# A change to a kernel

A Trainium2 kernel in raw Bass for eight cores. Each change is traced through the code before it is run; then its result is given, and at the end why.

## The inputs

From the reference program:

~~~python
D_MODEL = 1024
BATCH = 16
SEQ = 2048
DEPTH = 1
DEC_BATCH = 16
DEC_SEQ = 4096
PAST_LEN = 128
N_HEADS = 8
QK_NOPE_DIM = 64
QK_ROPE_DIM = 32
QK_DIM = QK_NOPE_DIM + QK_ROPE_DIM
V_HEAD_DIM = 64
Q_LORA_RANK = 256
KV_LORA_RANK = 128
ATTN_WIDTH = N_HEADS * V_HEAD_DIM
ROPE_THETA = 10000.0
Q_BLOCK = 128
LRU_WIDTH = D_MODEL
LRU_BLOCKS = 8
LRU_BLOCK_DIM = LRU_WIDTH // LRU_BLOCKS
CONV_WIDTH = 4
LRU_C = 8.0
N_DIRECTIONS = 2
D_FF = 2816
FFN_RESIDUAL = 0.5
N_SUBLAYERS = 3
EPS = 1e-6
SPLIT_POINTS = (
    Q_LORA_RANK,
    Q_LORA_RANK + KV_LORA_RANK,
    Q_LORA_RANK + KV_LORA_RANK + QK_ROPE_DIM,
    Q_LORA_RANK + KV_LORA_RANK + QK_ROPE_DIM + LRU_WIDTH,
    Q_LORA_RANK + KV_LORA_RANK + QK_ROPE_DIM + 2 * LRU_WIDTH,
    Q_LORA_RANK + KV_LORA_RANK + QK_ROPE_DIM + 2 * LRU_WIDTH + D_MODEL,
)
COMBINED_WIDTH = Q_LORA_RANK + KV_LORA_RANK + QK_ROPE_DIM + 2 * LRU_WIDTH + 2 * D_MODEL
kernel_name = "hybrid_mla_rglru_macaron_encoder"
def setup_inputs(seed: int = 0) -> dict:
    key = jax.random.key(seed)
    ks = jax.random.split(key, 32)
    f32 = jnp.float32
    def normal(k, shape, scale):
        return jax.random.normal(k, shape, f32) * scale
    u = jax.random.uniform(ks[24], (DEPTH, N_DIRECTIONS, LRU_WIDTH), f32, minval=0.9, maxval=0.999)
    a_base = u ** (1.0 / LRU_C)
    lru_lambda = jnp.log(a_base) - jnp.log1p(-a_base)
    return {
        "x_prompt": normal(ks[0], (BATCH, SEQ, D_MODEL), 1.0),
        "x_sample": normal(ks[1], (DEC_BATCH, DEC_SEQ, D_MODEL), 1.0),
        "c_prompt": normal(ks[2], (BATCH, D_MODEL), 1.0),
        "c_sample": normal(ks[3], (DEC_BATCH, D_MODEL), 1.0),
        "w_ada": normal(ks[4], (DEPTH, D_MODEL, N_SUBLAYERS * 3 * D_MODEL), 0.5 * D_MODEL ** -0.5),
        "b_ada": normal(ks[5], (DEPTH, N_SUBLAYERS * 3 * D_MODEL), 0.02),
        "g_pre": 1.0 + normal(ks[6], (DEPTH, N_SUBLAYERS, D_MODEL), 0.05),
        "g_post": 1.0 + normal(ks[7], (DEPTH, N_SUBLAYERS, D_MODEL), 0.05),
        "w_ffn1_gu": normal(ks[8], (DEPTH, D_MODEL, 2 * D_FF), D_MODEL ** -0.5),
        "w_ffn1_down": normal(ks[9], (DEPTH, D_FF, D_MODEL), D_FF ** -0.5),
        "w_in": normal(ks[10], (DEPTH, D_MODEL, COMBINED_WIDTH), D_MODEL ** -0.5),
        "g_q_norm": 1.0 + normal(ks[11], (DEPTH, Q_LORA_RANK), 0.05),
        "g_kv_norm": 1.0 + normal(ks[12], (DEPTH, KV_LORA_RANK), 0.05),
        "w_q_b": normal(ks[13], (DEPTH, Q_LORA_RANK, N_HEADS * QK_DIM), Q_LORA_RANK ** -0.5),
        "w_kv_b": normal(ks[14], (DEPTH, KV_LORA_RANK, N_HEADS * (QK_NOPE_DIM + V_HEAD_DIM)), KV_LORA_RANK ** -0.5),
        "w_attn_o": normal(ks[15], (DEPTH, ATTN_WIDTH, D_MODEL), ATTN_WIDTH ** -0.5),
        "conv_w": normal(ks[16], (DEPTH, CONV_WIDTH, LRU_WIDTH), CONV_WIDTH ** -0.5),
        "conv_b": normal(ks[17], (DEPTH, LRU_WIDTH), 0.02),
        "lru_w_a": normal(ks[18], (DEPTH, N_DIRECTIONS, LRU_BLOCKS, LRU_BLOCK_DIM, LRU_BLOCK_DIM), LRU_BLOCK_DIM ** -0.5),
        "lru_b_a": normal(ks[19], (DEPTH, N_DIRECTIONS, LRU_WIDTH), 0.1),
        "lru_w_i": normal(ks[20], (DEPTH, N_DIRECTIONS, LRU_BLOCKS, LRU_BLOCK_DIM, LRU_BLOCK_DIM), LRU_BLOCK_DIM ** -0.5),
        "lru_b_i": normal(ks[21], (DEPTH, N_DIRECTIONS, LRU_WIDTH), 0.1),
        "lru_lambda": lru_lambda,
        "w_lru_o": normal(ks[22], (DEPTH, LRU_WIDTH, D_MODEL), LRU_WIDTH ** -0.5),
        "w_out": normal(ks[23], (DEPTH, D_MODEL, D_MODEL), D_MODEL ** -0.5),
        "w_ffn2_gu": normal(ks[25], (DEPTH, D_MODEL, 2 * D_FF), D_MODEL ** -0.5),
        "w_ffn2_down": normal(ks[26], (DEPTH, D_FF, D_MODEL), D_FF ** -0.5),
    }
~~~

## The kernel

This version passes the check below. Parts that the changes do not touch are left out, as marked.

~~~python
import contextlib
import collections
import numpy as np
import concourse.bass as bass
import concourse.mybir as mybir
from concourse.bass_utils import run_bass_kernel_spmd
from concourse.ap import AP
F32, BF16 = mybir.dt.float32, mybir.dt.bfloat16
AF = mybir.ActivationFunctionType
ALU = mybir.AluOpType
D = 1024
T = 512
DFF = 2816
NH = 8
NOC_FF = DFF // 128
EPS = 1e-6
N_CORES = 8
BIG = 1e18
T_MM = 0.24
T_SEM = 0.15
class _Op:
    __slots__ = ("eng", "fn", "deps", "dma_waits", "signal", "count", "dma_key", "dma_count", "waits",
                 "seq", "t_end", "t_start")
    def __init__(self, eng, fn, dma_key):
        self.eng = eng
        self.fn = fn
        self.deps = []
        self.dma_waits = []
        self.signal = False
# ... lines 30 to 36 left out
class Prog:
# ... lines 38 to 62 left out
    def add(self, eng, fn, r=(), w=(), dma_key=None):
# ... lines 64 to 95 left out
    def flush(self):
# ... lines 97 to 102 left out
        for op in ops:
            wd = self.waited[op.eng]
            need = {}
            for d in op.deps:
                s = self.esem[d.eng]
# ... lines 108 to 125 left out
        def emit_stream(engname, eng):
            for op in by_eng[engname]:
                for s, cnt in op.waits:
                    eng.wait_ge(s, cnt)
                ins = op.fn(eng)
                if op.dma_key is not None:
                    ins.then_inc(dsem[op.dma_key], 16)
                elif op.signal:
                    ins.then_inc(esem[op.eng], 1)
            wd = waited[engname]
            for s, cnt in finals:
                if wd.get(s.name, 0) < cnt:
                    wd[s.name] = cnt
                    eng.wait_ge(s, cnt)
# ... lines 140 to 155 left out
class Req:
    __slots__ = ("eng", "fn", "r", "w", "dur", "dma_key", "prio", "tbl", "nbytes", "ready", "co", "n")
    def __init__(self, eng, fn, r, w, dur, dma_key=None, tbl=None, nbytes=0, prio=None):
        self.eng = eng
        self.fn = fn
        self.r = list(r)
        self.w = list(w) + [k for k in self.r if isinstance(k, tuple) and k[0] == "ps" and k not in w]
        self.dur = dur
        self.dma_key = dma_key
        self.tbl = tbl
        self.nbytes = nbytes
        self.prio = prio
        self.ready = 0.0
        self.co = None
        self.n = 0
# ... lines 171 to 173 left out
        self.bufs = bufs
# ... lines 175 to 183 left out
class Sched:
# ... lines 185 to 196 left out
    def spawn(self, gen, prio, name):
        self.live += 1
        self.advance(Co(gen, prio, name), None)
    def signal(self, ev, n=1):
        c = self.events.get(ev, 0) + n
        self.events[ev] = c
        ws = self.event_wait.get(ev)
        if ws:
            go = [x for x in ws if x[1] <= c]
            self.event_wait[ev] = [x for x in ws if x[1] > c]
            for co, _ in go:
                self.advance(co, None)
# ... lines 209 to 232 left out
    def advance(self, co, value):
        while True:
# ... lines 235 to 240 left out
            if isinstance(q, Req):
# ... lines 242 to 245 left out
                pe_in = q.eng == "pe"
                for d in self.P.hazards(q.r, q.w):
                    e = d.t_end
                    if d.eng == q.eng:
                        if pe_in:
                            continue
                    elif d.dma_key is None:
                        e += T_SEM + (0.35 if pe_in else 0.0)
                    if e > t:
                        t = e
                if q.eng == "sp" and t > 0:
                    t += 0.5
                q.ready = t
# ... lines 259 to 288 left out
        bk = None
# ... lines 290 to 307 left out
    def run(self):
        P = self.P
        cache = {}
        while True:
# ... lines 312 to 319 left out
            self.pending[be].remove(q)
            dur = q.dur
            if be == "act" and q.tbl is not None and self.table not in self.TABLES[q.tbl]:
                self.table = self.TABLES[q.tbl][0]
                dur += 1.3
            if q.dma_key is not None:
                issue = 0.07 if be == "sp" else 0.6
                self.eng_free[be] = bs + issue
                self.dma_free = max(self.dma_free, bs) + q.nbytes / 200e3
                end = max(self.dma_free, bs + 2.0) + (0.5 if be == "sp" else 1.5)
                self.busy[be] += issue
            else:
                self.eng_free[be] = bs + dur
                self.busy[be] += dur
                end = bs + dur
            op = P.add(q.eng, q.fn, q.r, q.w, q.dma_key)
# ... lines 336 to 339 left out
        if self.live:
            for ev, ws in self.event_wait.items():
# ... lines 342 to 344 left out
def acq(pool, ticket=None, n=1):
    return ("acq", pool, ticket, n)
def need(ev, n=1):
    return ("need", ev, n)
U_UP = 8 * 256
U_DN = NOC_FF * 128
U_W = 2 * 8 * 128
U_M = 2 * 12 * 128
U_O = 2 * 8 * 128
U_LG = 4 * 128
N_W = 18
def _ffn_layout(w_gu, w_dn):
    wg = w_gu[:, :DFF].reshape(8, 128, NOC_FF, 128)
    wu = w_gu[:, DFF:].reshape(8, 128, NOC_FF, 128)
    gu = np.stack([wg, wu], axis=3)
    gu = gu.transpose(2, 1, 0, 3, 4)
    dn = w_dn.reshape(NOC_FF, 128, 8, 128).transpose(2, 1, 0, 3)
# ... lines 362 to 375 left out
    wq = np.concatenate([wqb[..., 0:64].reshape(2, 128, 512), wqb[..., 64:80].reshape(2, 128, 128),
                         wqb[..., 80:96].reshape(2, 128, 128)], axis=-1).transpose(1, 0, 2)
    parts["wq"] = np.ascontiguousarray(wq).ravel()
    wkv = inp["w_kv_b"][0].reshape(128, NH, 128)
# ... lines 380 to 423 left out
    first = ap2[:, 0:1]
# ... lines 425 to 433 left out
def build(seq_lens, order, wsize, woffs, coltile=True):
# ... lines 435 to 437 left out
    NS = len(seq_lens)
    SMAX = max(seq_lens)
# ... lines 440 to 443 left out
        for ti in range(S // T):
# ... lines 445 to 447 left out
        return nc.dram_tensor(name, list(shape), dt, kind="ExternalInput").ap()
    def dscr(name, shape, dt):
        return nc.dram_tensor(name, list(shape), dt, kind="Internal").ap()
# ... lines 451 to 472 left out
    V_d = [dscr("V%d" % s, [4, 128, S // 128, 128], BF16) for s, S in enumerate(seq_lens)]
# ... lines 474 to 482 left out
    with stack:
# ... lines 484 to 486 left out
        S_ = Sched(P)
        def sb(name, shape, dt):
            return stack.enter_context(nc.sbuf_tensor("sb_" + name, list(shape), dt))
        def mkpool(name, n, shape, dt):
            return Pool(name, [sb("%s%d" % (name, i), shape, dt) for i in range(n)])
        pp = [stack.enter_context(nc.psum_tensor("pp%d" % i, [128, 1024], F32)) for i in range(4)]
        PS = Pool("ps", pp)
        WS = mkpool("ws", 4, [128, U_M], BF16)
        HT = mkpool("ht", 2, [128, 8, T], BF16)
        FT = mkpool("ft", 2, [128, 8, T], F32)
        AC = mkpool("ac", 1, [128, NOC_FF, T], BF16)
        GP = mkpool("g", 4, [128, 1024], F32)
        HP = mkpool("h", 5, [128, 512], F32)
        BP = mkpool("b", 6, [128, 1024], BF16)
# ... lines 501 to 508 stand in the diff
        l_rr = sb("l_rr", [128, 1024], F32)
        l_ii = sb("l_ii", [128, 1024], F32)
        l_a2 = sb("l_a2", [128, 1024], F32)
        l_hf = sb("l_hf", [128, 1024], F32)
        l_wg = sb("l_wg", [128, 4, 128], BF16)
        l_st = sb("l_st", [128, 2], F32)
        ones_b = sb("ones_b", [128, 128], BF16)
        twos_b = sb("twos_b", [128, 128], BF16)
        modp = sb("modp", [128, 3, 3, NS, 8], F32)
# ... lines 518 to 528 left out
        wq_s = sb("wq_s", [128, 2, 768], BF16)
        wkv_s = sb("wkv_s", [128, 1024], BF16)
# ... lines 531 to 536 left out
        def bk(i, h):
            return ("ps", 2 * i + h)
        def rel(pool, *idx):
# ... lines 540 to 545 stand in the diff
            if bias is not None:
                kw["bias"] = bias
                np_ += 1
            if scale is not None:
                kw["scale"] = scale
                if not isinstance(scale, float):
                    np_ += 1
            tbl = {AF.Exp: "exp", AF.Tanh: "tanh", AF.Ln: "ln", AF.Sqrt: "sqrt", AF.Silu: "silu"}.get(func)
            dur = 0.19 + 0.09 * np_ + n / 1200.0
            return Req("act", lambda e: e.activation(out=out, in_=in_, func=func, **kw), r, w, dur, tbl=tbl)
        def cpy(eng, out, in_, r, w, n=512, fast=1.0):
            if eng == "act":
                return act(out, in_, AF.Identity, r, w, n)
            return Req(eng, lambda e: e.tensor_copy(out=out, in_=in_), r, w, 0.17 + n / 960.0 / fast)
        def tt(eng, out, in0, in1, op, r, w, n=512, fast=1.0):
            dur = 0.17 + n / 960.0 / fast if eng == "dve" else 0.3 + n / 430.0
            return Req(eng, lambda e: e.tensor_tensor(out=out, in0=in0, in1=in1, op=op), r, w, dur)
        def ts(eng, out, in0, s1, s2, op0, op1, r, w, n=512, fast=1.0):
            dur = 0.2 + n / 960.0 / fast if eng == "dve" else 0.3 + n / 600.0
            return Req(eng, lambda e: e.tensor_scalar(out=out, in0=in0, scalar1=s1, scalar2=s2, op0=op0, op1=op1),
                       r, w, dur)
# ... lines 567 to 569 left out
        def dma(out, in_, key, r, w, nbytes, q="sp", prio=None):
            return Req(q, lambda e: e.dma_start(out=out, in_=in_), r, w, 0.0, dma_key=key, nbytes=nbytes, prio=prio)
        def memset(eng, ap, val, w):
            return Req(eng, lambda e: e.memset(ap, val), (), w, 0.3)
        def gelem(pool, i):
            return (pool.name, i)
        def setup():
# ... lines 577 to 588 left out
            yield act(lam[:], lam[:], AF.Exp, ["lam"], ["lam"], 16, scale=-1.0)
            yield act(lam[:], lam[:], AF.Ln, ["lam", "one_c"], ["lam"], 16, bias=one_c[:, 0:1])
            yield ts("dve", nsp[:], lam[:], -8.0, None, ALU.mult, ALU.bypass, ["lam"], ["nsp"], 16)
# ... lines 592 to 598 stand in the diff
        def mods():
# ... lines 600 to 633 left out
        def consts():
            for name, dst, n in (("wq", wq_s[:].rearrange("p a n -> p (a n)"), 1536), ("wkv", wkv_s[:], 1024)):
                src, _ = wsrc(name, 0, n)
                yield dma(dst, src, "c_" + name, (), [name], 128 * n * 4, q="pool")
        UNIT = {"up1": ("up1", U_UP), "dn1": ("dn1", U_DN), "W": ("win", U_W), "M": ("wm", U_M), "O": ("wout", U_O),
                "up2": ("up2", U_UP), "dn2": ("dn2", U_DN)}
        seen_w = set()
        def wload(sub):
            for n, (kind, u) in enumerate(sub):
                name, usz = UNIT[kind]
                wi = yield acq(WS)
# ... lines 645 to 656 left out
        wq = collections.deque()
        wcount = [0]
        def next_w():
            wcount[0] += 1
# ... lines 661 to 669 stand in the diff
            rel(PS, sl)
            yield act(rt[:], rt[:], AF.Exp, [("h", out)], [("h", out)], 512, scale=-0.5)
        def accum(acc, bi):
# ... lines 673 to 675 left out
        def n0(a, ticket):
# ... lines 677 to 695 left out
            for p in range(4):
                gi = yield acq(GP)
                gt = GP.bufs[gi]
                yield dma(two(gt[:]), x_d[g][:, 2 * p:2 * p + 2, :], ("g", gi), (), [("g", gi)], 524288)
                yield tt("dve", two(gt[:]), two(gt[:]), bc2(HP.bufs[hi][:]), ALU.mult, [("g", gi), ("h", hi)], [("g", gi)], 1024)
                for k in range(2):
                    fc = 2 * p + k
                    yield act(HT.bufs[ht][:, fc, :], gt[:, k * 512:(k + 1) * 512], AF.Identity,
                              [("g", gi), ("modp", 0, 1), ("modp", 0, 0)], [("ht", ht, fc)], 512,
                              scale=modp[:, 0, 1, s, fc:fc + 1], bias=modp[:, 0, 0, s, fc:fc + 1])
                    S_.signal(("hT0", a, "k"))
                rel(GP, gi)
            rel(HP, hi)
        hts = {}
# ... lines 710 to 712 left out
        def norm_mid(job, ft, acc, j, eps, epsk, xsrc, xkey, xdst, dkey, jn, ticket, name):
# ... lines 714 to 745 left out
            for p in range(4):
                gi = yield acq(GP)
                gt = GP.bufs[gi]
                yield tt("dve", two(gt[:]), f[:, 2 * p:2 * p + 2, :], bc2(HP.bufs[hi][:]), ALU.mult,
                         [("ft", ft, p), ("h", hi)], [("g", gi)], 1024)
                for k in range(2):
                    fc = 2 * p + k
                    yield act(HT.bufs[ht][:, fc, :], gt[:, k * 512:(k + 1) * 512], AF.Identity,
                              [("g", gi), ("modp", jn, 1), ("modp", jn, 0)], [("ht", ht, fc)], 512,
                              scale=modp[:, jn, 1, s, fc:fc + 1], bias=modp[:, jn, 0, s, fc:fc + 1])
                    S_.signal((name, job, "k"))
                rel(GP, gi)
            rel(HP, hi)
            rel(FT, ft)
        def norm_out(job, ft, acc):
            s, ti, t0, g = job
# ... lines 762 to 779 left out
        PR_NORM, PR_EV, PR_ATT, PR_L, PR_MAIN, PR_BG = 0.0, 0.5, 1.0, 1.2, 2.0, 3.0
# ... lines 781 to 790 left out
        def u_up(job, kind, name):
# ... lines 792 to 795 left out
            for oc in range(NOC_FF):
                yield next_w()
                wi = wq.popleft()
# ... lines 799 to 809 stand in the diff
        def sq_evac(sl, ft, p, st):
# ... lines 811 to 823 left out
        def u_down(job, kind, ticket, done):
# ... lines 825 to 827 left out
            for p in range(4):
                sl = yield acq(PS)
                for h in range(2):
# ... lines 831 to 841 stand in the diff
        acn = [0]
        def lat(job, sl0, sl1):
            s, ti, t0, g = job
            S = seq_lens[s]
# ... lines 846 to 854 left out
            yield cpy("act", k_[0:48, :], pp[sl1][0:48, 512:1024], [bk(sl1, 1)], [("h", hkr)], 512)
            rel(PS, sl1)
            bq, bkv = yield acq(BP, None, 2)
# ... lines 858 to 866 stand in the diff
            yield act(rt[:], pp[sl][:], AF.Ln, [bk(sl, 0), bk(sl, 1), "eps"], [("g", gr)], 1024, bias=eps_t[:, 0:1],
                      scale=1.0 / 256)
            rel(PS, sl)
# ... lines 870 to 879 left out
            gcs = yield acq(GP)
            cs = GP.bufs[gcs]
            yield dma(two(cs[:]), rope_d[ti], ("g", gcs), (), [("g", gcs)], 524288)
# ... lines 883 to 900 stand in the diff
            pk2 = [bk(sl, 0), bk(sl, 1)]
            yield tt("dve", two(G1[:]), two(pp[sl][:]), bc2(c_), ALU.mult, pk2 + [("g", gcs)], [("g", g1)], 1024)
            yield tt("dve", two(G2[:]), two(pp[sl][:]), bc2(s_), ALU.mult, pk2 + [("g", gcs)], [("g", g2)], 1024)
# ... lines 904 to 923 left out
            yield dma(KR_d[s][:, t0:t0 + T].rearrange("(a p) t -> p a t", a=2), two(B[0:16, :]), ("bst", bo), [("b", bo)],
                      [("KR", s, ti)], 32768)
            rel(BP, bo)
# ... lines 927 to 944 stand in the diff
                    outs.append((V_d[s][:, :, kc, :].rearrange("j p e -> p j e"), ("V", s, kc)))
                S_.spawn(lat_store(sl, outs, ("QKV", s)), PR_EV, "vst")
            rel(BP, bkv)
# ... lines 948 to 960 left out
        def w_evac(job, sl, kind, c):
# ... lines 962 to 992 left out
            S_.signal(ev)
        def u_W(job):
            yield need(("hTb", job))
            ht = hts.pop(("hTb", job))
            h = HT.bufs[ht]
            keep = []
            for u in range(N_W):
                yield next_w()
                wi = wq.popleft()
# ... lines 1002 to 1012 stand in the diff
                    if u == 1:
                        S_.spawn(lat(job, keep[0], keep[1]), PR_EV, "lat")
# ... lines 1015 to 1045 left out
        def u_M(job, tk_mg, tk_ft):
# ... lines 1047 to 1052 left out
            for u in range(4):
# ... lines 1054 to 1057 left out
                wi = wq.popleft()
                wv = WS.bufs[wi][:, 0:U_M].rearrange("p (a k n) -> p a k n", a=2, k=12)
# ... lines 1060 to 1072 stand in the diff
            S_.signal("otfree")
            ft = yield acq(FT, tk_ft)
            tk = tk_hT[job]
# ... lines 1076 to 1079 left out
            for p in range(4):
                yield next_w()
                wi = wq.popleft()
# ... lines 1083 to 1093 stand in the diff
        def lru():
            yield need("setup")
            for s in order:
                S = seq_lens[s]
# ... lines 1098 to 1100 left out
                for c in range(8):
                    src, _ = wsrc("wlg", c, U_LG)
                    yield dma(l_wg[:].rearrange("p a n -> p (a n)"), src, "l_wg", (), ["l_wg"], 262144 * 2, q="pool")
                    for d in range(2):
                        for bi in range(nb):
                            b = bi if d == 0 else nb - 1 - bi
                            t0 = b * 1024
                            if d == 0:
                                lo = max(t0 - 1, 0)
                                hi = min(t0 + 1026, S)
                                o = lo - (t0 - 1)
                                yield dma(l_xl[:, o:o + hi - lo], XL_d[s][:, c, lo:hi], "l_xl",
# ... lines 1113 to 1123 left out
                            else:
# ... lines 1125 to 1127 left out
                                yield dma(l_xl[:, 0:1024], GY_d[s][:, c, t0:t0 + 1024], "l_gy",
                                          [("GY", s, ti, c // 2 * 2) for ti in (2 * b, 2 * b + 1)], ["l_xl"], 262144)
# ... lines 1130 to 1138 stand in the diff
                            yield act(l_a2[:], l_rr[:], AF.Exp, ["l_rr", "nsp"], ["l_a2"], 1024,
                                      scale=nsp[:, d, c:c + 1], bias=nsp[:, d, c:c + 1])
# ... lines 1141 to 1158 left out
                            else:
# ... lines 1160 to 1162 left out
                                g0 = tiles[s][2 * b][3]
                                yield dma(HY_d[g0:g0 + 2, :, c, :].rearrange("g p t -> p g t"), two(l_xcb[:]), "l_yst",
                                          ["l_xcb"], [("HY", s, b, c)], 262144)
                                S_.signal(("HY", s, b))
        QSCALE = 96.0 ** -0.5
        pairs = [(s, j) for s in order for j in range(4)]
        CH = 1024
        def kv_load():
            yield need("setup")
            for n, (s, j) in enumerate(pairs):
                S = seq_lens[s]
                yield need(("QKV", s), 8 * (S // T))
                for ch in range(SMAX // CH):
                    if n > 0:
                        yield need(("kfree", n - 1, ch))
                    if ch < S // CH:
# ... lines 1179 to 1182 left out
                        for hl in range(2):
                            yield dma(Kp[64:96, hl, c0:c0 + CH], KR_d[s][:, c0:c0 + CH], ("kld", ch),
                                      [("KR", s, ti) for ti in tis], [("K", ch, hl)], 65536)
                        S_.signal(("kld", n, ch))
# ... lines 1187 to 1194 stand in the diff
            for n, (s, j) in enumerate(pairs):
                S = seq_lens[s]
# ... lines 1197 to 1215 left out
        def att_qk():
            nq = 0
            nn = 0
            for n, (s, j) in enumerate(pairs):
                S = seq_lens[s]
                nkc = S // 128
                tl = tiles[s]
                for (_, ti, t0, g) in tl:
                    nq += 1
                    yield need("qld", nq)
                    qi = qq.popleft()
                    qb = QB.bufs[qi]
                    for kc in range(nkc):
                        ch = kc // 8
                        if ti == 0 and kc % 8 == 0:
# ... lines 1231 to 1240 stand in the diff
                            S_.signal(("kfree", n, ch))
# ... lines 1242 to 1270 stand in the diff
                S = seq_lens[s]
                nkc = S // 128
                tl = tiles[s]
# ... lines 1274 to 1299 stand in the diff
        jobs = []
        for k in range(len(o) + 1):
# ... lines 1302 to 1312 left out
        units = []
        pend = None
        for kind, t in jobs:
# ... lines 1316 to 1324 left out
            else:
                units.append(("M", t))
                if pend is not None:
                    units.append(pend)
                units.append(("up2", t))
                pend = ("dn2", t)
        units.append(pend)
        sub = []
        tk_h = 0
        tk_f = 0
        tk_hT, tk_hTb, tk_hy, tk_mg, tk_ft = {}, {}, {}, {}, {}
        n0_jobs, m_jobs = [], []
        for kind, t in units:
# ... lines 1338 to 1341 left out
            elif kind == "up2":
                sub += [("up2", u) for u in range(NOC_FF)]
                tk_hT[t] = tk_h
                tk_h += 1
            elif kind == "W":
                sub += [("W", u) for u in range(N_W)]
                tk_hTb[t] = tk_h
                tk_h += 1
            elif kind == "M":
                sub += [("M", u) for u in range(4)] + [("O", u) for u in range(4)]
                m_jobs.append((t, tk_h))
# ... lines 1353 to 1434 left out
~~~

## The check

Each version is built for the chip and then run in the instruction-level simulator with its race detector on. The run must end, and the outputs must be finite and agree with the reference within bounds. A version can fail by a data race, a semaphore race, a deadlock, NaN or inf, wrong values, a read of memory that it has not written, or a refusal by the build. The simulator fills memory that was never written with NaN and refuses most reads of bytes that still belong to an earlier tile.

## Change 1, to the kernel above

~~~diff
--- before.py
+++ after.py
@@ -501,8 +501,9 @@
         PT = mkpool("pt", 4, [128, 1024], BF16)
         QB = mkpool("q", 2, [128, 2, T], BF16)
         OTb = sb("otb", [128, 4, T], BF16)
-        Kp = sb("Kp", [128, 2, SMAX], BF16)
-        Vp = sb("Vp", [128, SMAX // 128, 128], BF16)
+        KV = sb("KV", [128, 2 * SMAX + SMAX // 128 * 192], BF16)
+        Kp = KV[:, 0:2 * SMAX].rearrange("p (h t) -> p h t", h=2)
+        Vp = KV[:, 2 * SMAX:2 * SMAX + SMAX // 128 * 192].rearrange("p (k e) -> p k e", e=192)
         l_xl = sb("l_xl", [128, 1028], BF16)
         l_xc = sb("l_xc", [128, 1024], F32)
         l_xcb = sb("l_xcb", [128, 1024], BF16)
@@ -540,6 +541,22 @@
             S_.release(pool, *idx)
         def mm(out, lhsT, rhs, start, stop, r, w, dur=T_MM):
             return Req("pe", lambda e: e.matmul(out, lhsT, rhs, start=start, stop=stop), r, w, dur)
+        def mmg(items, r, w, dur=None):
+            def fn(e):
+                ins = None
+                for out, lhsT, rhs, start, stop in items:
+                    ins = e.matmul(out, lhsT, rhs, start=start, stop=stop)
+                return ins
+            return Req("pe", fn, r, w, T_MM * len(items) if dur is None else dur)
+        def chain(out, wv, rv, n, r, w, step=4, first=None):
+            k = 0
+            while k < n:
+                m = 1 if first is not None else min(step, n - k)
+                if first is not None:
+                    yield first(k)
+                yield mmg([(out, wv(i), rv(i), i == 0, i == n - 1) for i in range(k, k + m)],
+                          [x for i in range(k, k + m) for x in r(i)], w)
+                k += m
         def act(out, in_, func, r, w, n=512, bias=None, scale=None):
             kw = {}
             np_ = 0
@@ -592,7 +609,8 @@
             yield ts("dve", nsp2[:], lam[:], -4.0, None, ALU.mult, ALU.bypass, ["lam"], ["nsp2"], 16)
             lf = lrubh[:].rearrange("p a b c -> p (a b c)")
             yield ts("dve", lf, lf, 0.5, None, ALU.mult, ALU.bypass, ["lrubh"], ["lrubh"], 32)
-            yield memset("pool", Kp[96:128, :, :].rearrange("p h t -> p (h t)"), 0.0, ["kpad"])
+            yield memset("pool", KV[96:128, 0:2 * SMAX], 0.0, ["kpad"])
+            yield memset("pool", Vp[:, :, 64:128], 1.0, ["vones"])
             for i in range(2):
                 yield memset("pool", QB.bufs[i][96:128, :, :].rearrange("p h t -> p (h t)"), 0.0, [("qpad", i)])
             S_.signal("setup")
@@ -661,9 +679,8 @@
             return need("w", wcount[0])
         def rstd(acc, width, dim, eps, epsk, out):
             sl = yield acq(PS)
-            for h in range(width):
-                yield mm(pp[sl][:, 0:512], ones_b[:, :], BP.bufs[acc][:, h * 512:(h + 1) * 512], h == 0, h == width - 1,
-                         [("b", acc), "ones"], [bk(sl, 0)])
+            yield mmg([(pp[sl][:, 0:512], ones_b[:, :], BP.bufs[acc][:, h * 512:(h + 1) * 512], h == 0, h == width - 1)
+                       for h in range(width)], [("b", acc), "ones"], [bk(sl, 0)])
             rel(BP, acc)
             rt = HP.bufs[out]
             yield act(rt[:], pp[sl][:, 0:512], AF.Ln, [bk(sl, 0), epsk], [("h", out)], 512, bias=eps[:, 0:1], scale=1.0 / dim)
@@ -799,11 +816,9 @@
                 wv = WS.bufs[wi][:, 0:U_UP].rearrange("p (k n) -> p k n", k=8)
                 sl = yield acq(PS)
                 for hf in range(2):
-                    for kc in range(8):
-                        if oc == 0 and hf == 0:
-                            yield need((name, job, "k"), kc + 1)
-                        yield mm(pp[sl][:, hf * 512:(hf + 1) * 512], wv[:, kc, hf * 128:(hf + 1) * 128], h[:, kc, :],
-                                 kc == 0, kc == 7, [("ws", wi), ("ht", ht, kc)], [bk(sl, hf)])
+                    yield from chain(pp[sl][:, hf * 512:(hf + 1) * 512], lambda k: wv[:, k, hf * 128:(hf + 1) * 128],
+                                     lambda k: h[:, k, :], 8, lambda k: [("ws", wi), ("ht", ht, k)], [bk(sl, hf)],
+                                     first=(lambda k: need((name, job, "k"), k + 1)) if oc == 0 and hf == 0 else None)
                 rel(WS, wi)
                 S_.spawn(up_evac(sl, oc), PR_EV, "upev")
             rel(HT, ht)
@@ -831,11 +846,9 @@
                     yield next_w()
                     wi = wq.popleft()
                     wv = WS.bufs[wi][:, 0:U_DN].rearrange("p (k n) -> p k n", k=NOC_FF)
-                    for kc in range(NOC_FF):
-                        if p == 0 and h == 0:
-                            yield need(("ac", kc), acn[0])
-                        yield mm(pp[sl][:, h * 512:(h + 1) * 512], wv[:, kc, :], AC.bufs[0][:, kc, :], kc == 0,
-                                 kc == NOC_FF - 1, [("ws", wi), ("ac", kc)], [bk(sl, h)])
+                    yield from chain(pp[sl][:, h * 512:(h + 1) * 512], lambda k: wv[:, k, :], lambda k: AC.bufs[0][:, k, :],
+                                     NOC_FF, lambda k: [("ws", wi), ("ac", k)], [bk(sl, h)],
+                                     first=(lambda k: need(("ac", k), acn[0])) if p == 0 and h == 0 else None)
                     rel(WS, wi)
                 S_.spawn(sq_evac(sl, ft, p, st), PR_EV, "dnev")
             rel(AC, 0)
@@ -858,9 +871,8 @@
             yield act(BP.bufs[bq][:], cqt[:], AF.Square, [("g", gcq)], [("b", bq)], 1024)
             yield act(BP.bufs[bkv][:, 0:512], ckv[:], AF.Square, [("h", hkv)], [("b", bkv)], 512)
             sl = yield acq(PS)
-            for h in range(2):
-                yield mm(pp[sl][:, 0:512], ones_b[:, :], BP.bufs[bq][:, h * 512:(h + 1) * 512], h == 0, h == 1,
-                         [("b", bq), "ones"], [bk(sl, 0)])
+            yield mmg([(pp[sl][:, 0:512], ones_b[:, :], BP.bufs[bq][:, h * 512:(h + 1) * 512], h == 0, h == 1)
+                       for h in range(2)], [("b", bq), "ones"], [bk(sl, 0)])
             yield mm(pp[sl][:, 512:1024], twos_b[:, :], BP.bufs[bkv][:, 0:512], True, True, [("b", bkv), "twos"], [bk(sl, 1)])
             gr = yield acq(GP)
             rt = GP.bufs[gr]
@@ -883,18 +895,15 @@
             c_, s_ = cs[:, 0:512], cs[:, 512:1024]
             for q2 in range(2):
                 sl = yield acq(PS)
-                for h in range(2):
-                    j = 2 * q2 + h
-                    for kc in range(2):
-                        yield mm(pp[sl][:, h * 512:(h + 1) * 512], wq_s[:, kc, j * 128:(j + 1) * 128],
-                                 cqn[:, kc * 512:(kc + 1) * 512], kc == 0, kc == 1, ["wq", ("b", bq)], [bk(sl, h)])
+                yield mmg([(pp[sl][:, h * 512:(h + 1) * 512], wq_s[:, kc, (2 * q2 + h) * 128:(2 * q2 + h + 1) * 128],
+                            cqn[:, kc * 512:(kc + 1) * 512], kc == 0, kc == 1) for h in range(2) for kc in range(2)],
+                          ["wq", ("b", bq)], [bk(sl, 0), bk(sl, 1)])
                 S_.spawn(lat_store(sl, [(QN_d[g, 2 * q2:2 * q2 + 2].rearrange("j p t -> p j t"), ("QN", g, q2))], ("QKV", s)),
                          PR_EV, "qst")
             sl = yield acq(PS)
-            for h in range(2):
-                for kc in range(2):
-                    yield mm(pp[sl][:, h * 512:(h + 1) * 512], wq_s[:, kc, 512 + h * 128:640 + h * 128],
-                             cqn[:, kc * 512:(kc + 1) * 512], kc == 0, kc == 1, ["wq", ("b", bq)], [bk(sl, h)])
+            yield mmg([(pp[sl][:, h * 512:(h + 1) * 512], wq_s[:, kc, 512 + h * 128:640 + h * 128],
+                        cqn[:, kc * 512:(kc + 1) * 512], kc == 0, kc == 1) for h in range(2) for kc in range(2)],
+                      ["wq", ("b", bq)], [bk(sl, 0), bk(sl, 1)])
             rel(BP, bq)
             g1, g2 = yield acq(GP, None, 2)
             G1, G2 = GP.bufs[g1], GP.bufs[g2]
@@ -927,18 +936,14 @@
             S_.signal(("QKV", s))
             for q2 in range(2):
                 sl = yield acq(PS)
-                for h in range(2):
-                    j = 2 * q2 + h
-                    yield mm(pp[sl][:, h * 512:(h + 1) * 512], wkv_s[:, j * 128:(j + 1) * 128], ckn[:, 0:512], True, True,
-                             ["wkv", ("b", bkv)], [bk(sl, h)])
+                yield mmg([(pp[sl][:, h * 512:(h + 1) * 512], wkv_s[:, (2 * q2 + h) * 128:(2 * q2 + h + 1) * 128],
+                            ckn[:, 0:512], True, True) for h in range(2)], ["wkv", ("b", bkv)], [bk(sl, 0), bk(sl, 1)])
                 S_.spawn(lat_store(sl, [(KN_d[s][2 * q2:2 * q2 + 2, :, t0:t0 + T].rearrange("j p t -> p j t"),
                                          ("KN", s, ti, q2))], ("QKV", s)), PR_EV, "kst")
             for q2 in range(2):
                 sl = yield acq(PS)
-                for h in range(2):
-                    a = 2 * q2 + h
-                    yield mm(pp[sl][:, h * 512:(h + 1) * 512], ckn[:, a * 128:(a + 1) * 128], wkv_s[:, 512:1024], True, True,
-                             ["wkv", ("b", bkv)], [bk(sl, h)])
+                yield mmg([(pp[sl][:, h * 512:(h + 1) * 512], ckn[:, (2 * q2 + h) * 128:(2 * q2 + h + 1) * 128],
+                            wkv_s[:, 512:1024], True, True) for h in range(2)], ["wkv", ("b", bkv)], [bk(sl, 0), bk(sl, 1)])
                 outs = []
                 for h in range(2):
                     kc = ti * 4 + 2 * q2 + h
@@ -1002,11 +1007,9 @@
                 wv = WS.bufs[wi][:, 0:U_W].rearrange("p (a k n) -> p a k n", a=2, k=8)
                 sl = yield acq(PS)
                 for a in range(2):
-                    for kc in range(8):
-                        if u == 0 and a == 0:
-                            yield need(("hTb", job, "k"), kc + 1)
-                        yield mm(pp[sl][:, a * 512:(a + 1) * 512], wv[:, a, kc, :], h[:, kc, :], kc == 0, kc == 7,
-                                 [("ws", wi), ("ht", ht, kc)], [bk(sl, a)])
+                    yield from chain(pp[sl][:, a * 512:(a + 1) * 512], lambda k: wv[:, a, k, :], lambda k: h[:, k, :], 8,
+                                     lambda k: [("ws", wi), ("ht", ht, k)], [bk(sl, a)],
+                                     first=(lambda k: need(("hTb", job, "k"), k + 1)) if u == 0 and a == 0 else None)
                 rel(WS, wi)
                 if u < 2:
                     keep.append(sl)
@@ -1060,13 +1063,10 @@
                 for a in range(2):
                     oc = 2 * u + a
                     sl = yield acq(PS)
-                    for kc in range(12):
-                        if kc < 4:
-                            yield mm(pp[sl][:, 0:512], wv[:, a, kc, :], OTb[:, kc, :], kc == 0, kc == 3,
-                                     [("ws", wi), "otb"], [bk(sl, 0)])
-                        else:
-                            yield mm(pp[sl][:, 512:1024], wv[:, a, kc, :], hy[:, kc - 4, :], kc == 4, kc == 11,
-                                     [("ws", wi), ("ht", ht, kc - 4)], [bk(sl, 1)])
+                    yield from chain(pp[sl][:, 0:512], lambda k: wv[:, a, k, :], lambda k: OTb[:, k, :], 4,
+                                     lambda k: [("ws", wi), "otb"], [bk(sl, 0)])
+                    yield from chain(pp[sl][:, 512:1024], lambda k: wv[:, a, k + 4, :], lambda k: hy[:, k, :], 8,
+                                     lambda k: [("ws", wi), ("ht", ht, k)], [bk(sl, 1)])
                     S_.spawn(m_evac(job, sl, oc, mg, ba, bl), PR_EV, "mev")
                 rel(WS, wi)
             rel(HT, ht)
@@ -1083,11 +1083,9 @@
                 wv = WS.bufs[wi][:, 0:U_O].rearrange("p (a k n) -> p a k n", a=2, k=8)
                 sl = yield acq(PS)
                 for a in range(2):
-                    for kc in range(8):
-                        if p == 0 and a == 0:
-                            yield need(("mg", job, kc))
-                        yield mm(pp[sl][:, a * 512:(a + 1) * 512], wv[:, a, kc, :], HT.bufs[mg][:, kc, :], kc == 0, kc == 7,
-                                 [("ws", wi), ("ht", mg, kc)], [bk(sl, a)])
+                    yield from chain(pp[sl][:, a * 512:(a + 1) * 512], lambda k: wv[:, a, k, :],
+                                     lambda k: HT.bufs[mg][:, k, :], 8, lambda k: [("ws", wi), ("ht", mg, k)], [bk(sl, a)],
+                                     first=(lambda k: need(("mg", job, k))) if p == 0 and a == 0 else None)
                 rel(WS, wi)
                 S_.spawn(sq_evac(sl, ft, p, st), PR_EV, "oev")
             rel(HT, mg)
@@ -1130,9 +1128,9 @@
                             yield cpy("dve", l_xcb[:], l_xc[:], ["l_xc"], ["l_xcb"], 1024, fast=2.0)
                             for gi, buf, bkey in ((0, l_rr, "l_rr"), (1, l_ii, "l_ii")):
                                 sl = yield acq(PS)
-                                for h in range(2):
-                                    yield mm(pp[sl][:, h * 512:(h + 1) * 512], l_wg[:, 2 * d + gi, :],
-                                             l_xcb[:, h * 512:(h + 1) * 512], True, True, ["l_wg", "l_xcb"], [bk(sl, h)])
+                                yield mmg([(pp[sl][:, h * 512:(h + 1) * 512], l_wg[:, 2 * d + gi, :],
+                                            l_xcb[:, h * 512:(h + 1) * 512], True, True) for h in range(2)],
+                                          ["l_wg", "l_xcb"], [bk(sl, 0), bk(sl, 1)])
                                 yield act(buf[:], pp[sl][:], AF.Tanh, [bk(sl, 0), bk(sl, 1), "lrubh"], [bkey], 1024,
                                           scale=0.5, bias=lrubh[:, d, gi, c:c + 1])
                                 rel(PS, sl)
@@ -1187,8 +1185,10 @@
                     if n > 0:
                         yield need(("vfree", n - 1, ch))
                     if ch < S // CH:
-                        yield dma(Vp[:, ch * 8:(ch + 1) * 8, :], V_d[s][j, :, ch * 8:(ch + 1) * 8, :], ("vld", ch),
-                                  [("V", s, kc) for kc in range(ch * 8, ch * 8 + 8)], [("Vk", ch)], 262144)
+                        for hl in range(2):
+                            yield dma(Vp[:, ch * 8:(ch + 1) * 8, 128 * hl:128 * hl + 64],
+                                      V_d[s][j, :, ch * 8:(ch + 1) * 8, 64 * hl:64 * hl + 64], ("vld", ch),
+                                      [("V", s, kc) for kc in range(ch * 8, ch * 8 + 8)], [("Vk", ch, hl)], 262144)
                         S_.signal(("vld", n, ch))
         def q_load():
             yield need("setup")
@@ -1231,10 +1231,10 @@
                             yield need(("kld", n, ch))
                         yield need("pslack", nn - 3)
                         sl = yield acq(PS)
-                        for hl in range(2):
-                            yield mm(pp[sl][:, hl * 512:(hl + 1) * 512], Kp[:, hl, kc * 128:(kc + 1) * 128], qb[:, hl, :],
-                                     True, True, [("K", ch), ("K", ch, 0), ("K", ch, 1), "kpad", ("qpad", qi)] +
-                                     [("q", qi, x) for x in range(3)], [bk(sl, hl)])
+                        yield mmg([(pp[sl][:, hl * 512:(hl + 1) * 512], Kp[:, hl, kc * 128:(kc + 1) * 128], qb[:, hl, :],
+                                    True, True) for hl in range(2)],
+                                  [("K", ch), ("K", ch, 0), ("K", ch, 1), "kpad", ("qpad", qi)] +
+                                  [("q", qi, x) for x in range(3)], [bk(sl, 0), bk(sl, 1)])
                         S_.spawn(att_exp(sl, nn), PR_ATT, "exp")
                         nn += 1
                         if ti == len(tl) - 1 and kc % 8 == 7:
@@ -1242,29 +1242,24 @@
                     rel(QB, qi)
                 for ch in range(S // CH, SMAX // CH):
                     S_.signal(("kfree", n, ch))
-        def att_sum(os, n, nkc, idx, pa, pb):
-            yield tt("dve", PT.bufs[pb][:], PT.bufs[pa][:], PT.bufs[pb][:], ALU.add, [("pt", pa), ("pt", pb)], [("pt", pb)],
-                     1024, fast=2.0)
-            rel(PT, pa)
-            yield need(("ones", n), idx)
-            for hl in range(2):
-                yield mm(pp[os][64 * hl:64 * hl + 64, 512:1024], ones_b[:, 64 * hl:64 * hl + 64],
-                         PT.bufs[pb][:, hl * 512:(hl + 1) * 512], idx == 0, idx == nkc // 2 - 1,
-                         ["ones", ("pt", pb)], [bk(os, 1)], 0.12)
-            rel(PT, pb)
-            S_.signal(("ones", n))
-        def att_fin(os, s, j, g, n, nkc):
-            yield need(("ones", n), nkc // 2)
-            hi = yield acq(HP)
-            rc = HP.bufs[hi]
-            yield Req("dve", lambda e: e.reciprocal(out=rc[:], in_=pp[os][:, 512:1024]), [bk(os, 1)], [("h", hi)], 3.4)
+        def att_fin(os, s, j, g):
+            h1, h2 = yield acq(HP, None, 2)
+            t, rc = HP.bufs[h1], HP.bufs[h2]
+            pa, pb = pp[os][:, 0:512], pp[os][:, 512:1024]
+            yield cpy("act", rc[0:64, :], pa[64:128, :], [bk(os, 0)], [("h", h2)], 512)
+            yield cpy("act", rc[64:128, :], pb[0:64, :], [bk(os, 1)], [("h", h2)], 512)
+            yield cpy("dve", t[0:64, :], pa[0:64, :], [bk(os, 0)], [("h", h1)], 512)
+            yield cpy("dve", t[64:128, :], pb[64:128, :], [bk(os, 1)], [("h", h1)], 512)
+            rel(PS, os)
+            yield Req("dve", lambda e: e.reciprocal(out=rc[:], in_=rc[:]), [("h", h2)], [("h", h2)], 3.4)
             bo = yield acq(BP)
-            yield tt("dve", BP.bufs[bo][:, 0:512], pp[os][:, 0:512], rc[:], ALU.mult, [bk(os, 0), ("h", hi)], [("b", bo)])
-            rel(PS, os)
-            rel(HP, hi)
+            yield tt("dve", BP.bufs[bo][:, 0:512], t[:], rc[:], ALU.mult, [("h", h1), ("h", h2)], [("b", bo)])
+            rel(HP, h1, h2)
             yield dma(OT_d[g][:, j, :], BP.bufs[bo][:, 0:512], ("bst", bo), [("b", bo)], [("OT", g, j)], 131072)
             rel(BP, bo)
             S_.signal(("OT", g))
+        def vw(kc, hl):
+            return Vp[:, kc, 64 * hl:64 * hl + 128]
         def att_pv():
             nn = 0
             for n, (s, j) in enumerate(pairs):
@@ -1274,26 +1269,21 @@
                 for (_, ti, t0, g) in tl:
                     yield need(("P", nn))
                     os = yield acq(PS)
-                    prev = None
                     for kc in range(nkc):
                         ch = kc // 8
                         if ti == 0 and kc % 8 == 0:
                             yield need(("vld", n, ch))
                         yield need(("P", nn))
                         pi = pq.pop(nn)
-                        for hl in range(2):
-                            yield mm(pp[os][64 * hl:64 * hl + 64, 0:512], Vp[:, kc, 64 * hl:64 * hl + 64],
-                                     PT.bufs[pi][:, hl * 512:(hl + 1) * 512], kc == 0, kc == nkc - 1,
-                                     [("Vk", ch), ("pt", pi)], [bk(os, 0)], 0.12)
+                        yield mmg([(pp[os][:, hl * 512:(hl + 1) * 512], vw(kc, hl), PT.bufs[pi][:, hl * 512:(hl + 1) * 512],
+                                    kc == 0, kc == nkc - 1) for hl in range(2)], [("Vk", ch, 0), ("Vk", ch, 1), ("pt", pi), "vones"],
+                                  [bk(os, 0), bk(os, 1)])
+                        rel(PT, pi)
                         nn += 1
                         S_.signal("pslack")
-                        if kc % 2 == 0:
-                            prev = pi
-                        else:
-                            S_.spawn(att_sum(os, (n, ti), nkc, kc // 2, prev, pi), PR_ATT, "asum")
                         if ti == len(tl) - 1 and kc % 8 == 7:
                             S_.signal(("vfree", n, ch))
-                    S_.spawn(att_fin(os, s, j, g, (n, ti), nkc), PR_ATT, "afin")
+                    S_.spawn(att_fin(os, s, j, g), PR_ATT, "afin")
                 for ch in range(S // CH, SMAX // CH):
                     S_.signal(("vfree", n, ch))
         o = list(order)
~~~

### Trace

1. Hunks in order.
- `Kp` and `Vp` become views of one tensor `KV`. A V row widens from 128 to 192 columns.
- `mmg` and `chain` are new: several matmuls form one request.
- `setup` zeroes `KV[96:128, 0:2*SMAX]` and writes 1.0 to `Vp[:, :, 64:128]` under `"vones"`.
- `rstd`, `u_up`, `u_down`, `lat`, `u_W`, `u_M`, the O unit, `lru` and `att_qk` use grouped matmuls on the same PSUM halves.
- `kv_load` sends V as two DMAs under `("Vk", ch, hl)`.
- `att_sum` goes. `att_fin` takes two `HP` slots and makes four copies out of PSUM.
- `att_pv` makes two full 128-column products, one per bank, and releases `PT` directly.

2. Who writes each byte of `Vp`? DMA hl=0 writes columns 0:64, hl=1 writes 128:192, and the memset writes 64:128. The read `Vp[:, kc, 64 * hl:64 * hl + 128]` is 0:128 (V0, ones) or 64:192 (ones, V1). The matmul names `("Vk", ch, 0)`, `("Vk", ch, 1)` and `"vones"`. Loading waits for `"setup"`, signalled after the memsets. For ch=0, kc 0..7 are loaded; the last, ch=3, covers kc 24..31. All bytes have a writer and a key.

3. Are the values right? hl=0 gives output partitions 0:64 = PV and 64:128 = row sums in bank 0. hl=1 gives 0:64 = sums and 64:128 = PV in bank 1. `rc[0:64]` takes `pa[64:128]`, `rc[64:128]` takes `pb[0:64]`, and `t` takes `pa[0:64]` and `pb[64:128]`. The final multiply is numerator times reciprocal of the same head's sum.

4. Can ScalarE and VectorE collide on a bank in `att_fin`? The ACT copy of `pa` and the DVE copy of `pa` both name `bk(os, 0)`. `Req` adds every "ps" read key to `self.w`, so the two conflict and are ordered. Bank 1 is treated the same way. `rel(PS, os)` follows all four. The copies have one input each, and the final `tensor_tensor` inputs both start at partition 0.

5. Does grouping lose a wait or completion? `emit_stream` places waits ahead of the first matmul and `then_inc` on the returned last one. The Trainium skill's TensorE page states that MATMULs start and complete in program order, so the last completion covers the group. Each grouped request names both banks where both are written.

6. Does `chain` change start or stop flags or capture a late loop variable? For n=8, k=0 emits 0..3 with start at 0; k=4 emits 4..7 with stop at 7. For n=22 the last group is 20, 21, with stop at 21. With `first`, m=1, and each k waits as before. In `u_M` the second chain reads `wv[:, a, k + 4, :]` with `hy[:, k, :]`, matching 4..11 with kc-4. `yield from` evaluates the lambdas inside the current iteration, so `a` and `wv` are current.

7. Accumulation in `att_pv`: kc=0 starts each bank and kc=31 stops it for S=4096. The banks differ, so one `start` cannot clear the other's bits. The removed sums shared the `os` tile; their `("ones", n)` waits and signals leave together. Each `PT` slot is now released once, right after its matmul, so no slot is kept for pairing.

8. Do two V DMAs on one semaphore mix? Both are issued before `("vld", n, ch)`, and the consumer names both keys, so it needs the later full count. Per-op counting is in left-out lines. The K path already uses `("kld", ch)` for several transfers, and nothing printed waits for only the first V half.

9. Can holding `os` while acquiring two `HP` slots hang? There are five slots. `n0` and the norms hold one while using PSUM; `lat` holds at least two. A cycle would need exhausted `PS` as well; the releases in `lat` and the evacuations are partly left out. It stays possible but unshown.

10. Space, in bytes per partition. SMAX is 4096. Sixteen sequences of each kind over eight cores suggest NS=4; the caller is left out.
- WS 24576, HT 16384, FT 32768, AC 22528: 96256.
- GP 16384, HP 10240, BP 12288, PT 8192: 143360.
- QB 4096, OTb 4096: 151552.
- KV (8192 + 32·192)·2 = 28672: 180224.
- l_xl 2056, l_xc 4096, l_xcb 2048: 188424.
- l_rr, l_ii, l_a2, l_hf 16384: 204808.
- l_wg 1024, l_st 8, ones and twos 512: 206352.
- modp 1152, wq_s 3072, wkv_s 2048: 212624.

11. What is the limit? The Trainium skill's SBUF page gives 224 KiB less 16 KiB of descriptor scratch, about 208 KiB or 212992 bytes. The printed tensors leave 368. Before the change they left 4464, and V grew by 4096.

12. Do unprinted tensors fit in 368? Their uses are printed. `lam`, `nsp` and `nsp2` are processed with n=16, 64 bytes each in fp32, so 192. `lrubh` has 32 values, 128 more: 320. `eps_t` and `one_c` add 8, giving 212952 and leaving 40. The four conv taps and bias for eight blocks would take 160 in fp32 if held resident, their natural place, and would overrun. Any rounding of `l_xl` or `l_st` also uses those 40 bytes. The declarations and the construction of `nc`, which could alter the scratch, are left out, so this is strong but not certain.

13. Weighing. Data flow, banks, flags and keys of the new attention path close by steps 2 to 7. The `HP` cycle is only possible. The space total comes within 40 bytes of the limit before conv constants and alignment, and an allocation failure would precede everything else. The forecast is that the build refuses for lack of SBUF; the main doubt is the exact limit and the unprinted tensors.

Verdict before the run: the build refuses it (chance of passing: 42 in 100).

### Result

The version was refused by the build.

~~~text
AssertionError: ran out of SBUF while allocating tensor sb_wkv_s (dt.bfloat16[128, 1024]); need 2048B, have 1600B (base=227744, top=229344)
  line 1401, in kernel: _CACHE[key] = build(SEQ_LENS, ORDER, wbig.size, woffs)
  line 531, in build: wkv_s = sb("wkv_s", [128, 1024], BF16)
  line 489, in sb: return stack.enter_context(nc.sbuf_tensor("sb_" + name, list(shape), dt))
~~~

## Trying a fix

Steps 10 to 13 found it: V's 4096 extra bytes in `KV` leave `sb_wkv_s` 1600 of 2048 bytes, 448 short. A repair should return all 4096, since later tensors may follow. `PT` gives two slots back; `att_sum` no longer holds pairs, so `pslack` tightens to match.

~~~diff
--- before.py
+++ after.py
@@ -499,5 +499,5 @@
         HP = mkpool("h", 5, [128, 512], F32)
         BP = mkpool("b", 6, [128, 1024], BF16)
-        PT = mkpool("pt", 4, [128, 1024], BF16)
+        PT = mkpool("pt", 2, [128, 1024], BF16)
         QB = mkpool("q", 2, [128, 2, T], BF16)
         OTb = sb("otb", [128, 4, T], BF16)
@@ -1230,5 +1230,5 @@
                         if ti == 0 and kc % 8 == 0:
                             yield need(("kld", n, ch))
-                        yield need("pslack", nn - 3)
+                        yield need("pslack", nn - 1)
                         sl = yield acq(PS)
                         yield mmg([(pp[sl][:, hl * 512:(hl + 1) * 512], Kp[:, hl, kc * 128:(kc + 1) * 128], qb[:, hl, :],
~~~

Two `PT` slots fewer free 4096 bytes, exactly what `KV` added, so the total returns to that of the version that built. With `nn - 1` at most three score tiles are outstanding instead of five, two fewer, as `PT` has two slots fewer. The remaining risks are an unprinted use of `PT` and the `HP` cycle of step 9, which the build failure would have hidden; both look less likely than a pass. Chance of passing: 81 in 100.

The patched version failed with a data race.

~~~text
RaceCondition: Serialization hazard (Pool instruction with Q7 core 0 writing SBUF partitions 96-111 then Pool instruction with Q7 core 6 writing SBUF partitions 96-111): the earlier instruction is Pool instruction #9 and engine Pool is only synchronized with Pool instructions through #4 when the current instruction issues; two Q7 cores both reading, or both writing, the same 16 SBUF partitions at the same time can corrupt data and hang the Pool engine (seen on trn2 hardware). Make the Pool engine wait for the earlier instruction's completion before it issues the current one.
Earlier instruction:
I-90744 :  PL Memset out=[dt.bfloat16@sb_KV_set+1376256:[[14336, 32], [1, 8192]]] mode=Const constant=0 
Current instruction:
I-90745 :  PL Memset out=[dt.bfloat16@sb_KV_set+8256:[[14336, 128], [192, 32], [1, 64]]] mode=Const constant=16256  update:S[s_pool]++1
~~~

### A second try, on top of the first

The SBUF refusal is gone, so the first cause held; a fault that it hid now shows. Both instructions are Pool memsets in `setup`. The earlier fills `KV[96:128, 0:2 * SMAX]`: 32 partitions from 96, so core 0 serves 96-111. The current one, the change's added `"vones"` fill, covers 128 partitions from 0, so core 6 serves 96-111. The Trainium skill's GPSIMD engine reference says that consecutive Pool instructions are no barrier between Q7 cores. Pool is synchronized only through #4, and the earlier memset is #9; the keys `"kpad"` and `"vones"` differ, so no dependency joins them. The `QB` memsets after it, again from 96, would repeat the clash. A repair must order both neighbours or leave Pool; issuing `"vones"` on `dve` removes both clashes, and the matmuls still name that key.

~~~diff
--- before.py
+++ after.py
@@ -611,5 +611,5 @@
             yield ts("dve", lf, lf, 0.5, None, ALU.mult, ALU.bypass, ["lrubh"], ["lrubh"], 32)
             yield memset("pool", KV[96:128, 0:2 * SMAX], 0.0, ["kpad"])
-            yield memset("pool", Vp[:, :, 64:128], 1.0, ["vones"])
+            yield memset("dve", Vp[:, :, 64:128], 1.0, ["vones"])
             for i in range(2):
                 yield memset("pool", QB.bufs[i][96:128, :, :].rearrange("p h t -> p (h t)"), 0.0, [("qpad", i)])
~~~

In `setup`, the Pool queue again holds only the 96-partition memsets that the passing kernel had there, so their cores match. The ones columns overlap no V DMA and no K byte, and PE reaches them through `"vones"`. The instruction stream was complete in the last run, so space and the `HP` cycle did not stop it, though one moved request can shift the schedule. A later race or wrong value is the remaining doubt and weighs less. Chance of passing: 82 in 100.

The patched version passed the check.

The run confirms that the two-slot `PT`, the tighter `pslack` and the `dve` fill together pass the check; the patched version was not run on a chip. The patch cures both faults, and the widened V and grouped matmuls stay. It gives up look-ahead: at most three score tiles outstanding instead of five. No run tested `nn - 1` alone; that `att_exp` takes one `PT` slot per tile rests on left-out lines. Ordering both neighbours and leaving Pool are not the only repairs: by the same rule, a Pool fill split at partition 96 would also give the partitions from 96 on to the same cores as its neighbours. That was not run.

## Why change 1 failed

Two rules decide the case. The allocator's, from the message: tensors take their bytes in code order, and each must fit below the top. The excess therefore surfaces at a later tensor that the change does not touch; the narrower `Vp` had left enough room before.

The second fault, hidden until the build went through, falls under the GPSIMD rule that Q7 cores are counted from the start partition of the operand. Pool instructions that start at different partitions can give the same 16 partitions to two cores, and without a wait those cores may work at the same time. Different keys or bytes do not remove this hazard. Before the change, the neighbouring fills of `Kp` and `QB` both started at partition 96, so the same core served the same partitions in each.

On a chip. The build refuses this version, so no program exists and nothing reaches a chip.

The trace in hindsight. The forecast was right on space. Steps 10 to 12 decided it, and the cause is real.
- Step 11, "about 208 KiB or 212992 bytes" and "leave 368": the message's top is 229344; less 16384 of scratch, if that lies below the base, it is at most 212960, leaving at most 336.
- Step 12, "giving 212952 and leaving 40": the allocation is already 448 short at `wkv_s`. On the same reading, tensors and padding outside the trace's sum take 211360 - 210576 = 784 bytes before it, against its 328.
- Step 12, "Their uses are printed": declarations and setup lines there are left out.
- Step 13, "within 40 bytes of the limit": the same error.
- Step 13, "close by steps 2 to 7": step 2 gave every byte a writer and a key, but no step compared the start partitions of the Pool memsets, so the second fault was missed.

NS = 4 and the conv constants were guesses. Step 9's `HP` cycle did not occur: the patched version passed with five `HP` slots and the same `att_fin`. That settles it for the patched version's schedule only.

To carry over. When a change widens a resident SBUF tensor in a nearly full kernel, add up all allocations in order against the usable top, and count unprinted small tensors and padding as real bytes. Here 4096 extra bytes in `KV` surfaced as a 448-byte shortfall at `wkv_s`. When it adds a Pool compute instruction, compare its start partition with those of the Pool compute instructions that no wait separates from it: different keys and disjoint bytes do not keep two Q7 cores apart.
